# Re-basing the double-buffer semaphores in the feed-forward, projection and output-projection blocks, with a separate clear semaphore in the post-norm

A Trainium2 kernel in raw Bass, reviewed for correctness before it was run.

## The reference

~~~python
import math
import jax, jax.numpy as jnp
from jax import lax
import numpy as np
D_MODEL = 1024
BATCH = 1
SEQ = 512
DEPTH = 2
DEC_BATCH = 8
DEC_SEQ = 16
PAST_LEN = 512
CHUNK = 64
D_MIX = D_MODEL
H_A = 8
HEAD_DIM = 64
N_KV = 2
GROUP = H_A // N_KV
H_IDX = 8
D_IDX = 64
TOPK_MAX = 256
Q_BLOCK = 128
NUM_BUCKETS = 32
MAX_DISTANCE = 128
H_B = 4
DK_B = 64
DV_B = 64
C_CONV = 256
CONV_W = 31
D_FF = 2816
EPS = 1e-6
WIDTH_A = H_A * HEAD_DIM
WIDTH_B = H_B * DV_B
WIDTH_C = C_CONV
SPLIT_SIZES = (H_A * HEAD_DIM, N_KV * HEAD_DIM, N_KV * HEAD_DIM, H_IDX * D_IDX, D_IDX, H_IDX,
               H_B * DK_B, H_B * DK_B, H_B * DV_B, H_B * DV_B, 2 * C_CONV)
D_IN = sum(SPLIT_SIZES)
SPLIT_POINTS = tuple(int(v) for v in np.cumsum(SPLIT_SIZES)[:-1])
kernel_name = "hybrid_stream_dsa_hgrn2_conv_step"
def rms_norm(x, g):
    xf = x.astype(jnp.float32)
    y = xf * lax.rsqrt(jnp.mean(xf * xf, axis=-1, keepdims=True) + EPS)
    return (y * g.astype(jnp.float32)).astype(x.dtype)
def layer_norm(x, g, b):
    xf = x.astype(jnp.float32)
    mu = jnp.mean(xf, axis=-1, keepdims=True)
    xc = xf - mu
    y = xc * lax.rsqrt(jnp.mean(xc * xc, axis=-1, keepdims=True) + EPS)
    return (y * g.astype(jnp.float32) + b.astype(jnp.float32)).astype(x.dtype)
def half_ffn(x, norms, w_gu, w_down):
    h = rms_norm(x, norms[0])
    g, u = jnp.split(h @ w_gu, 2, axis=-1)
    return x + 0.5 * rms_norm((jax.nn.silu(g) * u) @ w_down, norms[1])
def t5_bucket(rel):
    half = NUM_BUCKETS // 2
    max_exact = half // 2
    n = jnp.abs(rel)
    big = max_exact + (jnp.log(jnp.maximum(n, 1).astype(jnp.float32) / max_exact)
                       / math.log(MAX_DISTANCE / max_exact) * (half - max_exact)).astype(jnp.int32)
    big = jnp.minimum(big, half - 1)
    return jnp.where(rel > 0, half, 0) + jnp.where(n < max_exact, n, big)
def dsa_block(q, qi, wi, k, v, ki, q_pos, topk, rel_bias):
    B, Q = q.shape[:2]
    L = k.shape[1]
    idx_logits = jnp.einsum('bqhd,bld->bqhl', qi, ki)
    score = jnp.einsum('bqh,bqhl->bql', wi, jax.nn.relu(idx_logits)).astype(jnp.float32)
    k_pos = jnp.arange(L, dtype=jnp.int32)
    admissible = (k_pos[None, :] // CHUNK) <= (q_pos[:, None] // CHUNK)
    score = jnp.where(admissible[None], score, -jnp.inf)
    _, idx = lax.top_k(score, topk)
    gather = jax.vmap(lambda a, i: a[i])
    k_sel = gather(k, idx)
    v_sel = gather(v, idx)
    valid = (idx // CHUNK) <= (q_pos[None, :, None] // CHUNK)
    bias = rel_bias[t5_bucket(idx - q_pos[None, :, None])].astype(jnp.float32)
    bias = jnp.transpose(bias.reshape(B, Q, topk, N_KV, GROUP), (0, 1, 3, 4, 2))
    s = jnp.einsum('bqhgd,bqjhd->bqhgj', q, k_sel).astype(jnp.float32) * (HEAD_DIM ** -0.5) + bias
    s = jnp.where(valid[:, :, None, None, :], s, -jnp.inf)
    p = jax.nn.softmax(s, axis=-1).astype(v.dtype)
    o = jnp.einsum('bqhgj,bqjhd->bqhgd', p, v_sel)
    return o.reshape(B, Q, WIDTH_A)
def dsa_prompt(q, qi, wi, k, v, ki, rel_bias):
    B, L = q.shape[:2]
    nb = L // Q_BLOCK
    topk = min(TOPK_MAX, L // 4)
    blk = lambda a: jnp.moveaxis(a.reshape(B, nb, Q_BLOCK, *a.shape[2:]), 1, 0)
    pos = jnp.arange(L, dtype=jnp.int32).reshape(nb, Q_BLOCK)
    o = lax.map(lambda xs: dsa_block(xs[0], xs[1], xs[2], k, v, ki, xs[3], topk, rel_bias),
                (blk(q), blk(qi), blk(wi), pos))
    return jnp.moveaxis(o, 0, 1).reshape(B, L, WIDTH_A)
def hgrn_inputs(q_b, f_b, i_b, lb):
    B, L = q_b.shape[:2]
    q = jax.nn.silu(q_b.astype(jnp.float32)).reshape(B, L, H_B, DK_B)
    z = f_b.astype(jnp.float32).reshape(B, L, H_B, DK_B)
    lb = lb.reshape(H_B, DK_B)
    log_f = jnp.logaddexp(jnp.log(lb), jnp.log1p(-lb) + jax.nn.log_sigmoid(z))
    k = (1.0 - lb) * jax.nn.sigmoid(-z)
    i = i_b.astype(jnp.float32).reshape(B, L, H_B, DV_B)
    return q, log_f, k, i
def hgrn_chunk(S, q, log_f, k, i):
    L = q.shape[1]
    A = jnp.cumsum(log_f, axis=1)
    causal = jnp.tril(jnp.ones((L, L), dtype=bool))
    diff = A[:, :, None] - A[:, None, :]
    decay = jnp.exp(jnp.where(causal[None, :, :, None, None], diff, -jnp.inf))
    scores = jnp.einsum('bihk,bijhk,bjhk->bhij', q, decay, k)
    o = (jnp.einsum('bhij,bjhv->bihv', scores, i)
         + jnp.einsum('bihk,bhkv->bihv', q * jnp.exp(A), S))
    A_last = A[:, -1]
    S_new = (jnp.exp(A_last)[..., None] * S
             + jnp.einsum('bjhk,bjhv->bhkv', jnp.exp(A_last[:, None] - A) * k, i))
    return S_new, o
def hgrn_prompt(q, log_f, k, i):
    B, L = q.shape[:2]
    nc = L // CHUNK
    to_chunks = lambda a: jnp.moveaxis(a.reshape(B, nc, CHUNK, *a.shape[2:]), 1, 0)
    S0 = jnp.zeros((B, H_B, DK_B, DV_B), jnp.float32)
    S, o = lax.scan(lambda S, xs: hgrn_chunk(S, *xs), S0,
                    (to_chunks(q), to_chunks(log_f), to_chunks(k), to_chunks(i)))
    return S, jnp.moveaxis(o, 0, 1).reshape(B, L, H_B, DV_B)
def hgrn_output(o, g_b, gnorm, dtype):
    B, L = o.shape[:2]
    on = o * lax.rsqrt(jnp.mean(o * o, axis=-1, keepdims=True) + EPS) * gnorm.astype(jnp.float32)
    out = on * jax.nn.silu(g_b.astype(jnp.float32).reshape(B, L, H_B, DV_B))
    return out.reshape(B, L, WIDTH_B).astype(dtype)
def conformer_conv(glu, buf, conv_w, conv_b, ln_g, ln_b):
    a, gate = jnp.split(glu, 2, axis=-1)
    u = a * jax.nn.sigmoid(gate)
    u_pad = jnp.concatenate([buf.astype(u.dtype), u], axis=1)
    y = lax.conv_general_dilated(u_pad, conv_w[:, None, :].astype(u.dtype), window_strides=(1,),
                                 padding='VALID', dimension_numbers=('NWC', 'WIO', 'NWC'),
                                 feature_group_count=C_CONV) + conv_b
    y = jax.nn.silu(layer_norm(y, ln_g, ln_b))
    return y, u_pad[:, -(CONV_W - 1):]
def token_mixer(h, past, w_in, w_out, rel_bias, lb, gnorm, conv_w, conv_b, ln_g, ln_b):
    B, L, _ = h.shape
    (q_a, k_a, v_a, qi, ki, wi, q_b, f_b, i_b, g_b, glu) = jnp.split(h @ w_in, SPLIT_POINTS, axis=-1)
    q_a = q_a.reshape(B, L, N_KV, GROUP, HEAD_DIM)
    k_a = k_a.reshape(B, L, N_KV, HEAD_DIM)
    v_a = v_a.reshape(B, L, N_KV, HEAD_DIM)
    qi = qi.reshape(B, L, H_IDX, D_IDX)
    wi = wi * (H_IDX ** -0.5)
    qb, log_f, kb, ib = hgrn_inputs(q_b, f_b, i_b, lb)
    if past is None:
        o_a = dsa_prompt(q_a, qi, wi, k_a, v_a, ki, rel_bias)
        S_new, o_b = hgrn_prompt(qb, log_f, kb, ib)
        buf = jnp.zeros((B, CONV_W - 1, C_CONV), h.dtype)
    else:
        k_c, v_c, ki_c, S0, buf = past
        k_all = jnp.concatenate([k_c.astype(k_a.dtype), k_a], axis=1)
        v_all = jnp.concatenate([v_c.astype(v_a.dtype), v_a], axis=1)
        ki_all = jnp.concatenate([ki_c.astype(ki.dtype), ki], axis=1)
        q_pos = k_c.shape[1] + jnp.arange(L, dtype=jnp.int32)
        topk = min(TOPK_MAX, k_all.shape[1] // 4)
        o_a = dsa_block(q_a, qi, wi, k_all, v_all, ki_all, q_pos, topk, rel_bias)
        S_new, o_b = hgrn_chunk(S0.astype(jnp.float32), qb, log_f, kb, ib)
    o_b = hgrn_output(o_b, g_b, gnorm, h.dtype)
    o_c, buf_new = conformer_conv(glu, buf, conv_w, conv_b, ln_g, ln_b)
    mix = jnp.concatenate([o_a.astype(h.dtype), o_b, o_c.astype(h.dtype)], axis=-1) @ w_out
    return mix, (k_a, v_a, ki, S_new.astype(h.dtype), buf_new)
def trunk_layer(x, past, norm_ffn1, ffn1_w_gate_up, ffn1_w_down, norm_mix, w_in, w_out, rel_bias, lb, gnorm,
                conv_w, conv_b, conv_ln_g, conv_ln_b, norm_ffn2, ffn2_w_gate_up, ffn2_w_down):
    x = half_ffn(x, norm_ffn1, ffn1_w_gate_up, ffn1_w_down)
    m, st = token_mixer(rms_norm(x, norm_mix[0]), past, w_in, w_out, rel_bias, lb, gnorm,
                        conv_w, conv_b, conv_ln_g, conv_ln_b)
    x = x + rms_norm(m, norm_mix[1])
    x = half_ffn(x, norm_ffn2, ffn2_w_gate_up, ffn2_w_down)
    return x, st
def setup_inputs(seed: int = 0) -> dict:
    key = jax.random.key(seed)
    ks = jax.random.split(key, 32)
    f32 = jnp.float32
    nrm = lambda k, shape, scale: jax.random.normal(k, shape, f32) * scale
    gain = lambda k, shape: 1.0 + 0.05 * jax.random.normal(k, shape, f32)
    return {
        "x_prompt": nrm(ks[0], (BATCH, SEQ, D_MODEL), 1.0),
        "x_sample": nrm(ks[1], (DEC_BATCH, DEC_SEQ, D_MODEL), 1.0),
        "cache_attn_k": nrm(ks[2], (DEPTH, DEC_BATCH, PAST_LEN, N_KV, HEAD_DIM), 1.0),
        "cache_attn_v": nrm(ks[3], (DEPTH, DEC_BATCH, PAST_LEN, N_KV, HEAD_DIM), 1.0),
        "cache_idx_k": nrm(ks[4], (DEPTH, DEC_BATCH, PAST_LEN, D_IDX), 1.0),
        "state_hgrn": nrm(ks[5], (DEPTH, DEC_BATCH, H_B, DK_B, DV_B), 0.5),
        "state_conv": nrm(ks[6], (DEPTH, DEC_BATCH, CONV_W - 1, C_CONV), 0.5),
        "norm_ffn1": gain(ks[7], (DEPTH, 2, D_MODEL)),
        "ffn1_w_gate_up": nrm(ks[8], (DEPTH, D_MODEL, 2 * D_FF), D_MODEL ** -0.5),
        "ffn1_w_down": nrm(ks[9], (DEPTH, D_FF, D_MODEL), D_FF ** -0.5),
        "norm_mix": gain(ks[10], (DEPTH, 2, D_MODEL)),
        "w_in": nrm(ks[11], (DEPTH, D_MODEL, D_IN), D_MODEL ** -0.5),
        "w_out": nrm(ks[12], (DEPTH, D_MIX, D_MODEL), D_MIX ** -0.5),
        "rel_bias": nrm(ks[13], (NUM_BUCKETS, H_A), 0.5),
        "hgrn_lb_logits": nrm(ks[14], (DEPTH, H_B * DK_B), 1.0),
        "hgrn_gnorm": gain(ks[15], (DEPTH, DV_B)),
        "conv_w": nrm(ks[16], (DEPTH, CONV_W, C_CONV), CONV_W ** -0.5),
        "conv_b": nrm(ks[17], (DEPTH, C_CONV), 0.02),
        "conv_ln_g": gain(ks[18], (DEPTH, C_CONV)),
        "conv_ln_b": nrm(ks[19], (DEPTH, C_CONV), 0.02),
        "norm_ffn2": gain(ks[20], (DEPTH, 2, D_MODEL)),
        "ffn2_w_gate_up": nrm(ks[21], (DEPTH, D_MODEL, 2 * D_FF), D_MODEL ** -0.5),
        "ffn2_w_down": nrm(ks[22], (DEPTH, D_FF, D_MODEL), D_FF ** -0.5),
    }
def reference(x_prompt, x_sample, cache_attn_k, cache_attn_v, cache_idx_k, state_hgrn, state_conv,
              norm_ffn1, ffn1_w_gate_up, ffn1_w_down, norm_mix, w_in, w_out, rel_bias,
              hgrn_lb_logits, hgrn_gnorm, conv_w, conv_b, conv_ln_g, conv_ln_b,
              norm_ffn2, ffn2_w_gate_up, ffn2_w_down):
    p_lb = jax.nn.softmax(hgrn_lb_logits.astype(jnp.float32), axis=0)
    lb_all = jnp.cumsum(p_lb, axis=0)
    lb_all = lb_all - lb_all[0]
    xp, xs = x_prompt, x_sample
    st_prompt = ([], [], [], [], [])
    st_sample = ([], [], [], [], [])
    for l in range(DEPTH):
        params = (norm_ffn1[l], ffn1_w_gate_up[l], ffn1_w_down[l], norm_mix[l], w_in[l], w_out[l], rel_bias,
                  lb_all[l], hgrn_gnorm[l], conv_w[l], conv_b[l], conv_ln_g[l], conv_ln_b[l],
                  norm_ffn2[l], ffn2_w_gate_up[l], ffn2_w_down[l])
        xp, sp = trunk_layer(xp, None, *params)
        past = (cache_attn_k[l], cache_attn_v[l], cache_idx_k[l], state_hgrn[l], state_conv[l])
        xs, ss = trunk_layer(xs, past, *params)
        for j in range(5):
            st_prompt[j].append(sp[j])
            st_sample[j].append(ss[j])
    k_p, v_p, ki_p, s_p, c_p = [jnp.stack(a, axis=0) for a in st_prompt]
    k_s, v_s, ki_s, s_s, c_s = [jnp.stack(a, axis=0) for a in st_sample]
    return (xp, xs, k_p, v_p, ki_p, s_p, c_p, k_s, v_s, ki_s, s_s, c_s)
_drawn_inputs = setup_inputs
def setup_inputs(seed=0):
    import zlib
    import numpy as np
    out = dict(_drawn_inputs(seed))
    spreads = {}
    factors = {'conv_ln_b': 2.763}
    for name, (base, spread) in spreads.items():
        noise = np.random.default_rng([zlib.crc32(name.encode()), seed]).standard_normal(out[name].shape)
        drawn = base * np.exp(spread * noise) if base else spread * noise
        out[name] = __import__('jax').numpy.asarray(drawn.astype(out[name].dtype))
    for name, factor in factors.items():
        out[name] = (out[name] * factor).astype(out[name].dtype)
    return out
~~~

## The kernel before

This version passed the check below.

Parts that the change does not touch are left out, as marked.

~~~python
from contextlib import ExitStack
import concourse.bass as bass
from concourse import mybir
F32 = mybir.dt.float32
I32 = mybir.dt.int32
ALU = mybir.AluOpType
ACT = mybir.ActivationFunctionType
DEPTH, D, DFF = 2, 1024, 2816
SEQ, NS, LS, PAST = 512, 8, 16, 512
TOK = SEQ + NS * LS
HALF = TOK // 2
KD = D // 128
KF = DFF // 128
CHUNK = 64
EPS = 1e-6
NEW = SEQ // 128
TAPS = 31
QI, KI, KA, VA, IB, QA, QB, FB, GB, CA, CG = 0, 4, 5, 6, 7, 9, 13, 15, 17, 19, 21
NPROJ = 23
TOPK_P, TOPK_S = SEQ // 4, (PAST + LS) // 4
LALL = PAST + LS
TAKEN = -3.0e38
BARRED = -1.0e30
MASKED = float(2.0 ** 100)
WI_SCALE = 8 ** -0.5
REL0 = PAST + LS - 1
NREL = 656
P_GAIN = {"ffn1": (0, 8), "mix": (16, 24), "ffn2": (32, 40)}
P_TAP, P_CB, P_LNG, P_LNB, P_GN = 48, 48 + 2 * TAPS, 50 + 2 * TAPS, 52 + 2 * TAPS, 54 + 2 * TAPS
NPAR = P_GN + 1
C_ID, C_BLK, C_WSEL, C_ROW, C_HEAD, C_BM = 0, 128, 256, 1280, 2304, 2432
NCONST = 2440
def build(nc, ins, outs):
    stack = ExitStack()
    with stack:
        def sb(name, shape, dt=F32):
            return stack.enter_context(nc.sbuf_tensor(name, shape, dt))
        all_sems = []
        def sem(name):
            s = stack.enter_context(nc.semaphore(name))
            all_sems.append(s)
            return s
        x = sb("x", [128, KD, TOK])
        h = sb("h", [128, KD, TOK])
# ... lines 45 to 54 left out
        ps = stack.enter_context(nc.psum_tensor("ps", [128, 8, 512], F32))
        mix = h
        act_t, proj = big, big
        ident = cst[:, C_ID:C_ID + 128]
# ... lines 59 to 63 left out
        class Carve:
            def __init__(self, at=0):
                self.at = at
            def __call__(self, *shape):
# ... lines 68 to 73 left out
                if len(shape) == 1:
                    return v
                names = "abcd"[:len(shape)]
                return v.rearrange(f"p ({' '.join(names)}) -> p {' '.join(names)}",
                                   **dict(zip(names, shape)))
        carve = Carve()
        y = carve(KD, TOK)
        dw = carve(2, KF, 128)
        sqb = carve(2, TOK)
        ssum = carve(TOK)
        rs = carve(TOK)
        sg = carve(2, TOK)
        def halves(view):
            return view.rearrange("p (a n) -> p a n", a=2)
        gw_in = [sem(f"gw_in{j}") for j in range(2)]
        dw_in = [sem(f"dw_in{j}") for j in range(2)]
        stored = sem("stored")
        par_in = sem("par_in")
        const_in, table_ready, table_out, toep_in, ones_ready = (
            sem("const_in"), sem("table_ready"), sem("table_out"), sem("toep_in"), sem("ones_ready"))
        lb_step, table_mm, x_in, lb_exp = sem("lb_step"), sem("table_mm"), sem("x_in"), sem("lb_exp")
        t_rel = arena[0:32, 0:8]
        t_hot = arena[0:32, 8:8 + NREL]
# ... lines 97 to 108 left out
                sp.dma_start(ins["table"], t_neg.unsqueeze(1).to_broadcast([8, 128, NREL])).then_inc(table_out, 16)
                sp.wait_ge(table_out, 16)
                table = ins["table"]
                sp.dma_start(toep[:], bass.AP(tensor=table.tensor, offset=REL0 - (SEQ - 128),
                                              ap=[[NREL - 1, 128], [128 * NREL, 8], [1, 512]])).then_inc(toep_in, 16)
                for hd in range(8):
                    sp.dma_start(toeps[16 * hd:16 * hd + 16, :],
                                 bass.AP(tensor=table.tensor, offset=hd * 128 * NREL + REL0 - PAST,
                                         ap=[[NREL - 1, 16], [1, LALL]])).then_inc(toep_in, 16)
                sp.wait_ge(toep_in, 16 * 9)
                sp.wait_ge(x_in, 16)
            @block.tensor
            def _(pe):
                pe.wait_ge(const_in, 80)
                for c in range(2):
                    pe.matmul(ps[0:8, c, 0:NREL // 2], t_rel, t_hot[:, c * (NREL // 2):(c + 1) * (NREL // 2)],
                              start=True, stop=True).then_inc(table_mm, 1)
            @block.scalar
            def _(act):
                for c in range(2):
                    act.wait_ge(table_mm, c + 1)
                    act.activation(t_neg[:, c * (NREL // 2):(c + 1) * (NREL // 2)], ps[0:8, c, 0:NREL // 2],
                                   ACT.Copy, scale=8.0).then_inc(table_ready, 1)
                act.wait_ge(lb_step, 3)
                act.activation(t_lbe[:, 0:4], t_lbe[:, 4:8], ACT.Exp).then_inc(lb_exp, 1)
            @block.gpsimd
            def _(pool):
                pool.memset(ones[:], 1.0).then_inc(ones_ready, 1)
            @block.vector
            def _(dve):
                dve.wait_ge(const_in, 80)
                l0, l1 = t_lbe[:, 0:2], t_lbe[:, 2:4]
                dve.tensor_tensor(t_lbm[:, 0:2], l0, l1, ALU.max).then_inc(lb_step, 1)
                dve.wait_ge(lb_step, 1)
                dve.tensor_tensor(t_lbe[:, 4:6], l0, t_lbm[:, 0:2], ALU.subtract).then_inc(lb_step, 1)
                dve.tensor_tensor(t_lbe[:, 6:8], l1, t_lbm[:, 0:2], ALU.subtract).then_inc(lb_step, 1)
                dve.wait_ge(lb_exp, 1)
                dve.tensor_tensor(t_lbm[:, 0:2], l0, l1, ALU.add).then_inc(lb_step, 1)
                dve.wait_ge(lb_step, 4)
                dve.reciprocal(t_lbm[:, 2:4], t_lbm[:, 0:2]).then_inc(lb_step, 1)
                dve.wait_ge(lb_step, 5)
                dve.tensor_tensor(t_lbe[:, 4:6], l0, t_lbm[:, 2:4], ALU.mult).then_inc(lb_step, 1)
                dve.tensor_tensor(t_lbe[:, 6:8], l1, t_lbm[:, 2:4], ALU.mult).then_inc(lb_step, 1)
                dve.wait_ge(lb_step, 7)
                dve.tensor_tensor(t_lb[:, 2:4], t_lbe[:, 4:6], t_lbe[:, 6:8], ALU.add).then_inc(lb_step, 1)
                dve.tensor_tensor(lb_all[:, 0, 0:2], t_lbe[:, 4:6], t_lbe[:, 4:6], ALU.subtract).then_inc(lb_step, 1)
                dve.wait_ge(lb_step, 8)
                dve.tensor_tensor(lb_all[:, 1, 0:2], t_lb[:, 2:4], t_lbe[:, 4:6], ALU.subtract).then_inc(lb_step, 1)
                dve.wait_ge(lb_step, 10)
                dve.tensor_scalar(lb_all[:, :, 2:4], lb_all[:, :, 0:2], -1.0, 1.0, ALU.mult, ALU.add).then_inc(lb_step, 1)
        def clear(sems):
            with nc.Block() as block:
                @block.sync
                def _(sp):
                    for s in sems:
                        sp.sem_clear(s)
        def ones_sum(pe, bank, view, done):
            for a in range(2):
                mm = pe.matmul(ps[:, bank + a, 0:HALF], ones[:], view[:, a * HALF:(a + 1) * HALF],
                               start=True, stop=True)
            mm.then_inc(done, 1)
        def prenorm(tag):
            squared, summed, total, root, rsqrt, h_ready = (
                sem(f"{tag}_{n}") for n in ("squared", "summed", "total", "root", "rsqrt", "h_ready"))
            def act_part(act):
                for k in range(KD):
                    if k >= 2:
                        act.wait_ge(summed, k)
                    act.activation(sqb[:, k % 2], x[:, k], ACT.Square).then_inc(squared, 1)
                act.wait_ge(total, 1)
                act.activation(halves(rs), ps[:, 0:2, 0:HALF], ACT.Sqrt, bias=EPS, scale=1.0 / D).then_inc(root, 1)
            def pe_part(pe):
                pe.wait_ge(summed, KD + 1)
                ones_sum(pe, 0, ssum, total)
            def dve_part(dve, gain):
                dve.memset(ssum, 0.0).then_inc(summed, 1)
                for k in range(KD):
                    dve.wait_ge(squared, k + 1)
                    dve.wait_ge(summed, k + 1)
                    dve.tensor_tensor(ssum, ssum, sqb[:, k % 2], ALU.add).then_inc(summed, 1)
                dve.wait_ge(root, 1)
                dve.reciprocal(rs, rs).then_inc(rsqrt, 1)
                dve.wait_ge(rsqrt, 1)
                for k in range(KD):
                    dve.scalar_tensor_tensor(out=h[:, k], in0=x[:, k], scalar=par[:, gain + k:gain + k + 1],
                                             in1=rs, op0=ALU.mult, op1=ALU.mult).then_inc(h_ready, 1)
            return act_part, pe_part, dve_part, h_ready
        def postnorm(tag, factor):
            y_done, evac, squared, summed, total, root, rsqrt, scaled, added = (
                sem(f"{tag}_{n}") for n in ("y_done", "y_copied", "y_squared", "y_summed", "y_total",
                                            "y_root", "y_rsqrt", "y_scaled", "x_added"))
            yv = y.rearrange("p (i j) n -> p i j n", j=2)
            def act_tile(act, i, j):
                act.wait_ge(y_done, i * 2 + (j + 1))
                act.wait_ge(summed, i * 2 + j)
                act.activation(halves(sqb[:, j]), ps[:, 4 * j:4 * j + 2, 0:HALF], ACT.Square).then_inc(squared, 1)
            def dve_tile(dve, i, j):
                dve.wait_ge(y_done, i * 2 + (j + 1))
                dve.wait_ge(squared, i * 2 + (j + 1))
                dve.tensor_copy(halves(yv[:, i, j, :]), ps[:, 4 * j:4 * j + 2, 0:HALF]).then_inc(evac, 1)
                dve.wait_ge(summed, i * 2 + (j + 1))
                dve.tensor_tensor(ssum, ssum, sqb[:, j], ALU.add).then_inc(summed, 1)
            def act_end(act):
                act.wait_ge(total, 1)
                act.activation(halves(rs), ps[:, 2:4, 0:HALF], ACT.Sqrt, bias=EPS / factor ** 2,
                               scale=1.0 / (D * factor ** 2)).then_inc(root, 1)
            def dve_end(dve, gain):
                dve.wait_ge(root, 1)
                dve.reciprocal(rs, rs).then_inc(rsqrt, 1)
                dve.wait_ge(rsqrt, 1)
                dve.wait_ge(evac, KD)
                for k in range(KD):
                    dve.scalar_tensor_tensor(out=y[:, k], in0=y[:, k], scalar=par[:, gain + k:gain + k + 1],
                                             in1=rs, op0=ALU.mult, op1=ALU.mult).then_inc(scaled, 1)
                for k in range(KD):
                    dve.wait_ge(scaled, k + 1)
                    dve.tensor_tensor(x[:, k], x[:, k], y[:, k], ALU.add).then_inc(added, 1)
            def pe_end(pe):
                pe.wait_ge(summed, KD + 1)
                ones_sum(pe, 2, ssum, total)
            return act_tile, act_end, dve_tile, dve_end, pe_end, y_done, evac, summed
        def ffn(l, tag, wgu, wd, gw0, dw0, after):
            act_pre, pe_pre, dve_pre, h_ready = prenorm(tag)
            act_tile, act_end, dve_tile, dve_end, pe_end, y_done, y_copied, y_summed = postnorm(tag, 0.5)
            gu_done, silu_ready, act_ready, ss_ready = (
                sem(f"{tag}_{n}") for n in ("gu_done", "silu_ready", "act_ready", "ss_ready"))
            act_v = act_t[:, 0:KF].rearrange("p (i j) n -> p i j n", j=2)
            wgu_v = wgu.rearrange("l (i j) p n -> l i j p n", j=2)
            wd_v = wd.rearrange("l (i j) p n -> l i j p n", j=2)
            with nc.Block() as block:
                @block.sync
                def _(sp):
                    for j in range(2):
                        sp.dma_start(dw[:, j], wd_v[l, 0, j]).then_inc(dw_in[j], 16)
                    with sp.Fori(0, KF // 2 - 1) as i:
                        for j in range(2):
                            sp.wait_ge(gu_done, i * 2 + (j + 1))
                            sp.dma_start(gw[:, j], wgu_v[l, i + 1, j]).then_inc(gw_in[j], 16)
                    after(sp, gu_done, KF)
                    with sp.Fori(0, KD // 2 - 1) as i:
                        for j in range(2):
                            sp.wait_ge(y_done, i * 2 + (j + 1))
                            sp.dma_start(dw[:, j], wd_v[l, i + 1, j]).then_inc(dw_in[j], 16)
                @block.tensor
                def _(pe):
                    pe_pre(pe)
                    pe.wait_ge(h_ready, KD)
                    with pe.Fori(0, KF // 2) as i:
                        for j in range(2):
                            pe.wait_ge(gw_in[j], i * 16 + (8 * gw0 + 16))
                            pe.wait_ge(act_ready, i * 2 + j)
                            for k in range(KD):
                                for u in range(2):
                                    for a in range(2):
                                        mm = pe.matmul(ps[:, 4 * j + 2 * u + a, 0:HALF],
                                                       gw[:, j, k, 128 * u:128 * u + 128],
                                                       h[:, k, a * HALF:(a + 1) * HALF],
                                                       start=(k == 0), stop=(k == KD - 1))
                            mm.then_inc(gu_done, 1)
                    pe.wait_ge(act_ready, KF + 1)
                    pe.wait_ge(ss_ready, 1)
                    with pe.Fori(0, KD // 2) as i:
                        for j in range(2):
                            pe.wait_ge(dw_in[j], i * 16 + (8 * dw0 + 16))
                            pe.wait_ge(y_summed, i * 2 + j)
                            for k in range(KF):
                                for a in range(2):
                                    mm = pe.matmul(ps[:, 4 * j + a, 0:HALF], dw[:, j, k],
                                                   act_t[:, k, a * HALF:(a + 1) * HALF],
                                                   start=(k == 0), stop=(k == KF - 1))
                            mm.then_inc(y_done, 1)
                    pe_end(pe)
                @block.scalar
                def _(act):
                    act_pre(act)
                    with act.Fori(0, KF // 2) as i:
                        for j in range(2):
                            act.wait_ge(gu_done, i * 2 + (j + 1))
                            act.wait_ge(act_ready, i * 2 + j)
                            act.activation(halves(sg[:, j]), ps[:, 4 * j:4 * j + 2, 0:HALF],
                                           ACT.Silu).then_inc(silu_ready, 1)
                    with act.Fori(0, KD // 2) as i:
                        for j in range(2):
                            act_tile(act, i, j)
                    act_end(act)
                @block.vector
                def _(dve):
                    dve_pre(dve, P_GAIN[tag][0])
                    dve.sem_inc(act_ready, 1)
                    with dve.Fori(0, KF // 2) as i:
                        for j in range(2):
                            dve.wait_ge(silu_ready, i * 2 + (j + 1))
                            dve.tensor_tensor(halves(act_v[:, i, j, :]), halves(sg[:, j]),
                                              ps[:, 4 * j + 2:4 * j + 4, 0:HALF], ALU.mult).then_inc(act_ready, 1)
                    dve.memset(ssum, 0.0).then_inc(y_summed, 1)
                    dve.sem_inc(ss_ready, 1)
                    with dve.Fori(0, KD // 2) as i:
                        for j in range(2):
                            dve_tile(dve, i, j)
                    dve_end(dve, P_GAIN[tag][1])
        def projections(l, gw0):
            act_pre, pe_pre, dve_pre, h_ready = prenorm("proj")
            done, copied_a, copied_d = sem("proj_done"), sem("proj_copied_act"), sem("proj_copied_dve")
            w = ins["w_in"].rearrange("l (i j) p n -> l i j p n", j=2)
            pv = proj[:].rearrange("p (i j c) n -> p i j c n", j=2, c=2)
            with nc.Block() as block:
                @block.sync
                def _(sp):
                    with sp.Fori(0, 5) as i:
                        for j in range(2):
                            sp.wait_ge(done, i * 2 + (j + 1))
                            sp.dma_start(gw[:, j], w[l, i + 1, j]).then_inc(gw_in[j], 16)
                    for j in range(2):
                        sp.wait_ge(done, 11 + j)
                        sp.dma_start(gw[:, j], ins["w_out"][l, j]).then_inc(gw_in[j], 16)
                def tiles(pe, j, n):
                    for k in range(KD):
                        for c in range(n):
                            for a in range(2):
                                mm = pe.matmul(ps[:, 4 * j + 2 * c + a, 0:HALF],
                                               gw[:, j, k, 128 * c:128 * c + 128],
                                               h[:, k, a * HALF:(a + 1) * HALF],
                                               start=(k == 0), stop=(k == KD - 1))
                    mm.then_inc(done, 1)
                @block.tensor
                def _(pe):
                    pe_pre(pe)
                    pe.wait_ge(h_ready, KD)
                    with pe.Fori(0, 5) as i:
                        for j in range(2):
                            pe.wait_ge(gw_in[j], i * 16 + (8 * gw0 + 16))
                            pe.wait_ge(copied_a, i * 2 + j)
                            pe.wait_ge(copied_d, i * 2 + j)
                            tiles(pe, j, 2)
                    for j in range(2):
                        pe.wait_ge(gw_in[j], 80 + 8 * gw0 + 16)
                        pe.wait_ge(copied_a, 10 + j)
                        pe.wait_ge(copied_d, 10 + j)
                        tiles(pe, j, 2 - j)
                @block.scalar
                def _(act):
                    act_pre(act)
                    act.sem_inc(copied_a, 1)
                    with act.Fori(0, 6) as i:
                        for j in range(2):
                            act.wait_ge(done, i * 2 + (j + 1))
                            act.activation(halves(pv[:, i, j, 0, :]), ps[:, 4 * j:4 * j + 2, 0:HALF],
                                           ACT.Copy).then_inc(copied_a, 1)
                @block.vector
                def _(dve):
                    dve_pre(dve, P_GAIN["mix"][0])
                    dve.sem_inc(copied_d, 1)
                    with dve.Fori(0, 5) as i:
                        for j in range(2):
                            dve.wait_ge(done, i * 2 + (j + 1))
                            dve.tensor_copy(halves(pv[:, i, j, 1, :]), ps[:, 4 * j + 2:4 * j + 4, 0:HALF]).then_inc(copied_d, 1)
                    dve.wait_ge(done, 11)
                    dve.tensor_copy(halves(pv[:, 5, 0, 1, :]), ps[:, 2:4, 0:HALF]).then_inc(copied_d, 1)
        def output_projection(l, gw0, after):
            act_tile, act_end, dve_tile, dve_end, pe_end, y_done, y_copied, y_summed = postnorm("mix", 1.0)
            w = ins["w_out"]
            with nc.Block() as block:
                @block.sync
                def _(sp):
                    for j in range(2):
                        sp.wait_ge(y_done, 2 * j + 2)
                        sp.dma_start(gw[:, j], w[l, j + 2]).then_inc(gw_in[j], 16)
                    after(sp, y_done, KD)
                @block.tensor
                def _(pe):
                    for d in range(KD):
                        s = d // 2
                        if d % 2 == 0:
                            pe.wait_ge(gw_in[s % 2], 8 * gw0 + 16 * (s // 2) + 16)
                        pe.wait_ge(y_summed, d)
                        for k in range(KD):
                            for a in range(2):
                                mm = pe.matmul(ps[:, 4 * (d % 2) + a, 0:HALF],
                                               gw[:, s % 2, k, 128 * (d % 2):128 * (d % 2) + 128],
                                               mix[:, k, a * HALF:(a + 1) * HALF],
                                               start=(k == 0), stop=(k == KD - 1))
                        mm.then_inc(y_done, 1)
                    pe_end(pe)
                @block.scalar
                def _(act):
                    with act.Fori(0, KD // 2) as i:
                        for j in range(2):
                            act_tile(act, i, j)
                    act_end(act)
                @block.vector
                def _(dve):
                    dve.memset(ssum, 0.0).then_inc(y_summed, 1)
                    with dve.Fori(0, KD // 2) as i:
                        for j in range(2):
                            dve_tile(dve, i, j)
                    dve_end(dve, P_GAIN["mix"][1])
        def flat(view):
            return view.rearrange("p a n -> p (a n)")
        def keys_of(t):
            return 128 * (t + 1), 64 * t * (t + 1)
        keep = Carve()
        tok = keep(5, 384)
        vnew = keep(NS, 128)
        msk = keep(1280)
        msk_s = keep(LALL)
        kid = keep(TOK)
        wi_t = keep(5, 8)
        kept = keep.at
        NIDX = 24
        lbc = sb("lbc", [128, 4])
        def select_and_convolve(l):
            carve = Carve(kept)
            rb = carve(3, LALL)
            wall = carve(NS, 128)
            icb = carve(2, PAST)
            up = carve(2, SEQ + TAPS - 1)
            us = carve(2, NS, LS + TAPS - 1)
            dg = carve(8, 128)
            yc = carve(2, TOK)
            top8 = carve(4, 8)
            sqc = proj[:, CG:CG + 2]
            qis = proj[:, NPROJ, 0:512].rearrange("p (b n) -> p b n", b=NS)
            mean, crs = proj[:, CA], proj[:, CA + 1]
            (tok_mm, vnew_mm, wall_mm, tok_ready, vnew_ready, wall_ready, kid_ready, logits, relu_done, weighed,
             mixed, barred, scored, topped, replaced, masks, ic_in, gate_sig, glu_ready, conv_in, padded,
             diag_ready, tap_done, conv_done, yc_ready, mean_mm, mean_ready, centred, csq_ready, cvar_mm, croot,
             crsqrt, cnorm, conv_out) = (
                sem(f"sel_{n}") for n in (
                    "tok_mm", "vnew_mm", "wall_mm", "tok_ready", "vnew_ready", "wall_ready", "kid_ready", "logits",
                    "relu_done", "weighed", "mixed", "barred", "scored", "topped", "replaced", "masks", "ic_in",
                    "gate_sig", "glu_ready", "conv_in", "padded", "diag_ready", "tap_done", "conv_done", "yc_ready",
                    "mean_mm", "mean_ready", "centred", "csq_ready", "cvar_mm", "croot", "crsqrt", "cnorm",
                    "conv_out"))
            ic_in1, qis_ready = sem("sel_ic_in1"), sem("sel_qis_ready")
            ic_sems = [ic_in, ic_in1]
            units = [(t, hd) for t in range(1, NEW) for hd in range(8)]
            rows = [(msk[:, keys_of(t)[1]:keys_of(t)[1] + keys_of(t)[0]], TOPK_P) for t in range(1, NEW)]
            rows.append((msk_s, TOPK_S))
            rounds = max(-(-k // 8) for _, k in rows)
            with nc.Block() as block:
                @block.sync
                def _(sp):
                    for g in range(2):
                        sp.dma_start(us[:, g, :, 0:TAPS - 1], ins["cb"][l, :, g]).then_inc(conv_in, 16)
                    for b in range(NS):
                        if b >= 2:
                            sp.wait_ge(logits, NIDX + b - 1)
                        sp.dma_start(icb[:, b % 2], ins["ic"][l, b]).then_inc(ic_sems[b % 2], 16)
                    for n, c in enumerate((KA, VA, KI)):
                        sp.dma_start(outs["kvi"][l, n], proj[:, c]).then_inc(conv_out, 16)
                    sp.wait_ge(padded, 1)
                    sp.wait_ge(glu_ready, 4)
                    sp.wait_ge(conv_in, 32)
                    sp.dma_start(outs["conv_p"][l], up[:, :, SEQ:]).then_inc(conv_out, 16)
                    sp.dma_start(outs["conv_s"][l], us[:, :, :, LS:]).then_inc(conv_out, 16)
                    sp.wait_ge(conv_out, 80)
                @block.gpsimd
                def _(pool):
                    pool.memset(up[:, :, 0:TAPS - 1], 0.0).then_inc(padded, 1)
                    for g in range(2):
                        pool.wait_ge(gate_sig, g + 1)
                        pool.tensor_tensor(up[:, g, TAPS - 1:], proj[:, CA + g, 0:SEQ], proj[:, CG + g, 0:SEQ],
                                           ALU.mult).then_inc(glu_ready, 1)
                        pool.tensor_tensor(us[:, g, :, TAPS - 1:],
                                           proj[:, CA + g, SEQ:].rearrange("p (b i) -> p b i", b=NS),
                                           proj[:, CG + g, SEQ:].rearrange("p (b i) -> p b i", b=NS),
                                           ALU.mult).then_inc(glu_ready, 1)
                    for g in range(2):
                        for w in range(TAPS):
                            n = g * TAPS + w
                            if n >= 8:
                                pool.wait_ge(tap_done, n - 7)
                            c = P_TAP + g * TAPS + w
                            pool.tensor_scalar(dg[:, n % 8], ident, par[:, c:c + 1], None, ALU.mult).then_inc(diag_ready, 1)
                    for g in range(2):
                        pool.wait_ge(mean_ready, 1)
                        pool.tensor_tensor(yc[:, g], yc[:, g], mean, ALU.subtract).then_inc(centred, 1)
                    for g in range(2):
                        pool.wait_ge(crsqrt, 1)
                        pool.wait_ge(centred, g + 1)
# ... lines 489 to 562 left out
                def _(act):
# ... lines 564 to 596 left out
                    for g in range(2):
                        act.wait_ge(cnorm, g + 1)
                        act.activation(mix[:, 6 + g], yc[:, g], ACT.Silu, bias=par[:, P_LNB + g:P_LNB + g + 1],
                                       scale=par[:, P_LNG + g:P_LNG + g + 1]).then_inc(conv_done, 1)
                @block.vector
# ... lines 602 to 654 left out
        def attend(l):
# ... lines 656 to 665 left out
            (bias_ready, s_done, low_ready, exp_done, recip_ready, p_ready, turned, pt_ready, pv_done, o_copied, kc_in0,
             kc_in1) = (sem(f"att_{n}") for n in (
                 "bias_ready", "s_done", "low_ready", "exp_done", "recip_ready", "p_ready", "turned", "pt_ready",
                 "pv_done", "o_copied", "cache_in0", "cache_in1"))
            qas_ready = sem("att_qas_ready")
            kc_sems = [kc_in0, kc_in1, sem("att_cache_in2")]
            NPU = 32
            units = [("p", t, hd) for t in range(NEW) for hd in range(8)] + [("s", b, 0) for b in range(NS)]
            NU = len(units)
            with nc.Block() as block:
# ... lines 676 to 690 left out
                def scores(pe, u):
# ... lines 692 to 695 left out
                    if kind == "p":
                        r, g = 64 * (hd // 4), hd % 4
                        keys, _ = keys_of(t)
                        pe.matmul(ps[:, q, 0:keys], proj[r:r + 64, QA + g, 128 * t:128 * t + 128],
                                  proj[r:r + 64, KA, 0:keys], start=True, stop=True).then_inc(s_done, 1)
                        return
                    b = t
                    new = slice(SEQ + LS * b, SEQ + LS * b + LS)
# ... lines 704 to 727 left out
                def values(pe, u):
                    kind, t, hd = units[u]
                    pe.wait_ge(pt_ready, u + 1)
                    if kind == "p":
# ... lines 732 to 737 left out
                        mm.then_inc(pv_done, 1)
                        return
                    b = t
                    if b == 0:
# ... lines 742 to 784 left out
                def _(dve):
# ... lines 786 to 808 left out
                    for u in range(NU + 1):
# ... lines 810 to 813 left out
                        if u >= 3 and (u - 3) % 8 == 7 and (u - 3) < NPU:
                            t = (u - 3) // 8
                            dve.wait_ge(pv_done, 8 * t + 8)
                            dve.tensor_copy(mix[:, 0:4, 128 * t:128 * t + 128],
                                            ps[:, 7, :].rearrange("p (g i) -> p g i", g=4)).then_inc(o_copied, 1)
                    dve.wait_ge(pv_done, NU)
                    dve.tensor_copy(mix[:, 0:4, SEQ:].rearrange("p g (b i) -> p g b i", b=NS),
                                    ps[:, 7, :].rearrange("p (b g i) -> p g b i", b=NS, g=4)).then_inc(o_copied, 1)
        def recur(l):
# ... lines 823 to 839 left out
            (s0_in, q_act, sig_f, sig_k, gate_act, lb_ready, f_ready, k_ready, level_mm, scored, folded_q, folded_k,
             folded_t, im_ready, kst_mm, kst_ready, u_mm, u_ready, state, new_scaled, new_ready, o_mm, o_copied,
             o_squared, osum_mm, oroot, orsqrt, o_normed, mixed, saved) = (sem(f"rec_{n}") for n in (
                 "s0_in", "q_act", "sig_f", "sig_k", "gate_act", "lb_ready", "f_ready", "k_ready", "level_mm",
                 "scored", "folded_q", "folded_k", "folded_t", "im_ready", "kst_mm", "kst_ready", "u_mm", "u_ready",
# ... lines 845 to 850 left out
            NP = len(prods)
            def fold_count(i):
                return 1 + min(i, 4) + 2 * max(i - 4, 0)
            with nc.Block() as block:
                @block.sync
# ... lines 856 to 970 left out
                def _(dve):
# ... lines 972 to 1033 left out
                    dve.wait_ge(u_ready, 4)
                    dve.sem_inc(state, 1)
                    for c in range(8):
                        dve.wait_ge(state, 2 * c + 2)
# ... lines 1038 to 1061 left out
                    dve.wait_ge(gate_act, 1)
                    dve.tensor_tensor(flat(mix[:, 4:6]), flat(o), flat(gate), ALU.mult).then_inc(mixed, 1)
        def mixer(l):
            select_and_convolve(l)
            attend(l)
            recur(l)
        def load_pairs(w, l, n0):
            def after(sp, done, n):
                for j in range(2):
                    sp.wait_ge(done, n - 1 + j)
                    sp.dma_start(gw[:, j], w[l, n0 + j]).then_inc(gw_in[j], 16)
            return after
        clear(all_sems)
        with nc.Fori(0, DEPTH) as l:
# ... lines 1076 to 1093 left out
def _constants(np):
# ... lines 1095 to 1112 left out
    for t in range(NREL):
        rel = t - REL0
        b = sum(abs(rel) >= s for s in starts) - 1
        hot[b + (16 if rel > 0 else 0), t] = 1.0
    return c.astype(np.float32), lv, hot.astype(np.float32)
def kernel(**inputs):
    import numpy as np
# ... lines 1120 to 1125 left out
    def chan(a, n):
        return np.moveaxis(a.reshape(a.shape[:-1] + (n, 128)), -1, -2)
    def pairs(w):
        l, _, n = w.shape
        return np.ascontiguousarray(w.reshape(l, KD, 128, n // 256, 256).transpose(0, 3, 2, 1, 4)).reshape(
            l, n // 256, 128, KD * 256)
    def gate_up(w):
        g, u = w[:, :, :DFF].reshape(DEPTH, D, KF, 128), w[:, :, DFF:].reshape(DEPTH, D, KF, 128)
        return pairs(np.stack([g, u], 3).reshape(DEPTH, D, 2 * DFF))
    def down(w):
        return np.ascontiguousarray(w.reshape(DEPTH, KF, 128, KD, 128).transpose(0, 3, 2, 1, 4)).reshape(
            DEPTH, KD, 128, KF * 128)
    heads = np.concatenate([np.r_[64 * g:64 * g + 64, 64 * (4 + g):64 * (4 + g) + 64] for g in range(4)])
    w_in = v["w_in"]
# ... lines 1140 to 1174 left out
    for name, a in arrays.items():
        args[f"in_{name}"] = np.ascontiguousarray(a)
        dt = _mybir.dt.from_np(args[f"in_{name}"].dtype)
        ins[name] = nc.dram_tensor(f"in_{name}", args[f"in_{name}"].shape, dt, kind="ExternalInput").ap()
    ins["table"] = nc.dram_tensor("bias_table", (8, 128, NREL), _mybir.dt.float32, kind="Internal").ap()
    for name, shape in shapes.items():
        outs[name] = nc.dram_tensor(f"out_{name}", shape, _mybir.dt.float32, kind="ExternalOutput").ap()
# ... lines 1182 to 1186 left out
    def states(s):
        s = s.reshape(DEPTH, 2, 64, -1, 2, 2, 64)
        s = np.stack([s[:, r_, :, :, :, r_] for r_ in range(2)], 1)
        return s.transpose(0, 3, 4, 1, 2, 5).reshape(DEPTH, -1, 4, 64, 64)
    cp = r["out_conv_p"].transpose(0, 3, 2, 1).reshape(DEPTH, 1, TAPS - 1, 256)
    cs = r["out_conv_s"].transpose(0, 3, 4, 2, 1).reshape(DEPTH, NS, TAPS - 1, 256)
    c = np.ascontiguousarray
    return (c(xo[:SEQ]).reshape(1, SEQ, D), c(xo[SEQ:]).reshape(NS, LS, D),
            c(kp[:, 0]).reshape(DEPTH, 1, SEQ, 2, 64), c(kp[:, 1]).reshape(DEPTH, 1, SEQ, 2, 64),
            c(kp[:, 2, :, :64]).reshape(DEPTH, 1, SEQ, 64), states(r["out_hgrn_p"]), c(cp),
# ... lines 1197 to 1199 left out
~~~

## The change

Each two-slot pipeline now starts with two free-slot credits on its semaphore, so tile n waits for n + 1 and no wait is for zero. The post-norm accumulator gets its own `cleared` semaphore, and `dve_start` hands out the two credits only once the memset of `ssum` has landed. `ss_ready` then becomes unnecessary, because the first down-projection tile already waits for a credit. The buffering depth and the arithmetic stay as they were.

~~~diff
--- before.py
+++ after.py
@@ -193,22 +193,26 @@
                     dve.scalar_tensor_tensor(out=h[:, k], in0=x[:, k], scalar=par[:, gain + k:gain + k + 1],
                                              in1=rs, op0=ALU.mult, op1=ALU.mult).then_inc(h_ready, 1)
             return act_part, pe_part, dve_part, h_ready
         def postnorm(tag, factor):
-            y_done, evac, squared, summed, total, root, rsqrt, scaled, added = (
-                sem(f"{tag}_{n}") for n in ("y_done", "y_copied", "y_squared", "y_summed", "y_total",
+            y_done, evac, squared, cleared, summed, total, root, rsqrt, scaled, added = (
+                sem(f"{tag}_{n}") for n in ("y_done", "y_copied", "y_squared", "y_cleared", "y_summed", "y_total",
                                             "y_root", "y_rsqrt", "y_scaled", "x_added"))
             yv = y.rearrange("p (i j) n -> p i j n", j=2)
             def act_tile(act, i, j):
                 act.wait_ge(y_done, i * 2 + (j + 1))
-                act.wait_ge(summed, i * 2 + j)
+                act.wait_ge(summed, i * 2 + (j + 1))
                 act.activation(halves(sqb[:, j]), ps[:, 4 * j:4 * j + 2, 0:HALF], ACT.Square).then_inc(squared, 1)
             def dve_tile(dve, i, j):
                 dve.wait_ge(y_done, i * 2 + (j + 1))
                 dve.wait_ge(squared, i * 2 + (j + 1))
                 dve.tensor_copy(halves(yv[:, i, j, :]), ps[:, 4 * j:4 * j + 2, 0:HALF]).then_inc(evac, 1)
-                dve.wait_ge(summed, i * 2 + (j + 1))
+                dve.wait_ge(summed, i * 2 + (j + 2))
                 dve.tensor_tensor(ssum, ssum, sqb[:, j], ALU.add).then_inc(summed, 1)
+            def dve_start(dve):
+                dve.memset(ssum, 0.0).then_inc(cleared, 1)
+                dve.wait_ge(cleared, 1)
+                dve.sem_inc(summed, 2)
             def act_end(act):
                 act.wait_ge(total, 1)
                 act.activation(halves(rs), ps[:, 2:4, 0:HALF], ACT.Sqrt, bias=EPS / factor ** 2,
                                scale=1.0 / (D * factor ** 2)).then_inc(root, 1)
@@ -223,16 +227,16 @@
                 for k in range(KD):
                     dve.wait_ge(scaled, k + 1)
                     dve.tensor_tensor(x[:, k], x[:, k], y[:, k], ALU.add).then_inc(added, 1)
             def pe_end(pe):
-                pe.wait_ge(summed, KD + 1)
+                pe.wait_ge(summed, KD + 2)
                 ones_sum(pe, 2, ssum, total)
-            return act_tile, act_end, dve_tile, dve_end, pe_end, y_done, evac, summed
+            return act_tile, act_end, dve_start, dve_tile, dve_end, pe_end, y_done, summed
         def ffn(l, tag, wgu, wd, gw0, dw0, after):
             act_pre, pe_pre, dve_pre, h_ready = prenorm(tag)
-            act_tile, act_end, dve_tile, dve_end, pe_end, y_done, y_copied, y_summed = postnorm(tag, 0.5)
-            gu_done, silu_ready, act_ready, ss_ready = (
-                sem(f"{tag}_{n}") for n in ("gu_done", "silu_ready", "act_ready", "ss_ready"))
+            act_tile, act_end, dve_start, dve_tile, dve_end, pe_end, y_done, y_summed = postnorm(tag, 0.5)
+            gu_done, silu_ready, act_ready = (
+                sem(f"{tag}_{n}") for n in ("gu_done", "silu_ready", "act_ready"))
             act_v = act_t[:, 0:KF].rearrange("p (i j) n -> p i j n", j=2)
             wgu_v = wgu.rearrange("l (i j) p n -> l i j p n", j=2)
             wd_v = wd.rearrange("l (i j) p n -> l i j p n", j=2)
             with nc.Block() as block:
@@ -255,23 +259,22 @@
                     pe.wait_ge(h_ready, KD)
                     with pe.Fori(0, KF // 2) as i:
                         for j in range(2):
                             pe.wait_ge(gw_in[j], i * 16 + (8 * gw0 + 16))
-                            pe.wait_ge(act_ready, i * 2 + j)
+                            pe.wait_ge(act_ready, i * 2 + (j + 1))
                             for k in range(KD):
                                 for u in range(2):
                                     for a in range(2):
                                         mm = pe.matmul(ps[:, 4 * j + 2 * u + a, 0:HALF],
                                                        gw[:, j, k, 128 * u:128 * u + 128],
                                                        h[:, k, a * HALF:(a + 1) * HALF],
                                                        start=(k == 0), stop=(k == KD - 1))
                             mm.then_inc(gu_done, 1)
-                    pe.wait_ge(act_ready, KF + 1)
-                    pe.wait_ge(ss_ready, 1)
+                    pe.wait_ge(act_ready, KF + 2)
                     with pe.Fori(0, KD // 2) as i:
                         for j in range(2):
                             pe.wait_ge(dw_in[j], i * 16 + (8 * dw0 + 16))
-                            pe.wait_ge(y_summed, i * 2 + j)
+                            pe.wait_ge(y_summed, i * 2 + (j + 1))
                             for k in range(KF):
                                 for a in range(2):
                                     mm = pe.matmul(ps[:, 4 * j + a, 0:HALF], dw[:, j, k],
                                                    act_t[:, k, a * HALF:(a + 1) * HALF],
@@ -283,9 +286,9 @@
                     act_pre(act)
                     with act.Fori(0, KF // 2) as i:
                         for j in range(2):
                             act.wait_ge(gu_done, i * 2 + (j + 1))
-                            act.wait_ge(act_ready, i * 2 + j)
+                            act.wait_ge(act_ready, i * 2 + (j + 1))
                             act.activation(halves(sg[:, j]), ps[:, 4 * j:4 * j + 2, 0:HALF],
                                            ACT.Silu).then_inc(silu_ready, 1)
                     with act.Fori(0, KD // 2) as i:
                         for j in range(2):
@@ -293,16 +296,15 @@
                     act_end(act)
                 @block.vector
                 def _(dve):
                     dve_pre(dve, P_GAIN[tag][0])
-                    dve.sem_inc(act_ready, 1)
+                    dve.sem_inc(act_ready, 2)
                     with dve.Fori(0, KF // 2) as i:
                         for j in range(2):
                             dve.wait_ge(silu_ready, i * 2 + (j + 1))
                             dve.tensor_tensor(halves(act_v[:, i, j, :]), halves(sg[:, j]),
                                               ps[:, 4 * j + 2:4 * j + 4, 0:HALF], ALU.mult).then_inc(act_ready, 1)
-                    dve.memset(ssum, 0.0).then_inc(y_summed, 1)
-                    dve.sem_inc(ss_ready, 1)
+                    dve_start(dve)
                     with dve.Fori(0, KD // 2) as i:
                         for j in range(2):
                             dve_tile(dve, i, j)
                     dve_end(dve, P_GAIN[tag][1])
@@ -336,37 +338,37 @@
                     pe.wait_ge(h_ready, KD)
                     with pe.Fori(0, 5) as i:
                         for j in range(2):
                             pe.wait_ge(gw_in[j], i * 16 + (8 * gw0 + 16))
-                            pe.wait_ge(copied_a, i * 2 + j)
-                            pe.wait_ge(copied_d, i * 2 + j)
+                            pe.wait_ge(copied_a, i * 2 + (j + 1))
+                            pe.wait_ge(copied_d, i * 2 + (j + 1))
                             tiles(pe, j, 2)
                     for j in range(2):
                         pe.wait_ge(gw_in[j], 80 + 8 * gw0 + 16)
-                        pe.wait_ge(copied_a, 10 + j)
-                        pe.wait_ge(copied_d, 10 + j)
+                        pe.wait_ge(copied_a, 11 + j)
+                        pe.wait_ge(copied_d, 11 + j)
                         tiles(pe, j, 2 - j)
                 @block.scalar
                 def _(act):
                     act_pre(act)
-                    act.sem_inc(copied_a, 1)
+                    act.sem_inc(copied_a, 2)
                     with act.Fori(0, 6) as i:
                         for j in range(2):
                             act.wait_ge(done, i * 2 + (j + 1))
                             act.activation(halves(pv[:, i, j, 0, :]), ps[:, 4 * j:4 * j + 2, 0:HALF],
                                            ACT.Copy).then_inc(copied_a, 1)
                 @block.vector
                 def _(dve):
                     dve_pre(dve, P_GAIN["mix"][0])
-                    dve.sem_inc(copied_d, 1)
+                    dve.sem_inc(copied_d, 2)
                     with dve.Fori(0, 5) as i:
                         for j in range(2):
                             dve.wait_ge(done, i * 2 + (j + 1))
                             dve.tensor_copy(halves(pv[:, i, j, 1, :]), ps[:, 4 * j + 2:4 * j + 4, 0:HALF]).then_inc(copied_d, 1)
                     dve.wait_ge(done, 11)
                     dve.tensor_copy(halves(pv[:, 5, 0, 1, :]), ps[:, 2:4, 0:HALF]).then_inc(copied_d, 1)
         def output_projection(l, gw0, after):
-            act_tile, act_end, dve_tile, dve_end, pe_end, y_done, y_copied, y_summed = postnorm("mix", 1.0)
+            act_tile, act_end, dve_start, dve_tile, dve_end, pe_end, y_done, y_summed = postnorm("mix", 1.0)
             w = ins["w_out"]
             with nc.Block() as block:
                 @block.sync
                 def _(sp):
@@ -379,9 +381,9 @@
                     for d in range(KD):
                         s = d // 2
                         if d % 2 == 0:
                             pe.wait_ge(gw_in[s % 2], 8 * gw0 + 16 * (s // 2) + 16)
-                        pe.wait_ge(y_summed, d)
+                        pe.wait_ge(y_summed, d + 1)
                         for k in range(KD):
                             for a in range(2):
                                 mm = pe.matmul(ps[:, 4 * (d % 2) + a, 0:HALF],
                                                gw[:, s % 2, k, 128 * (d % 2):128 * (d % 2) + 128],
@@ -396,9 +398,9 @@
                             act_tile(act, i, j)
                     act_end(act)
                 @block.vector
                 def _(dve):
-                    dve.memset(ssum, 0.0).then_inc(y_summed, 1)
+                    dve_start(dve)
                     with dve.Fori(0, KD // 2) as i:
                         for j in range(2):
                             dve_tile(dve, i, j)
                     dve_end(dve, P_GAIN["mix"][1])
~~~

## The check

The check is the build for the chip, then a run in the instruction-level simulator with its race detector on. The run must end, and the outputs must be finite and agree with the reference within bounds. The ways it can end:

A. it passes
B. a data race: two accesses to the same memory (SBUF, PSUM or DRAM) that nothing orders, a PSUM bank conflict among them
C. a semaphore race: a wait that different increments can meet, or an increment or clear that is not ordered with a wait and can change what the wait sees
D. deadlock or hang: instructions wait on each other for ever, whether the build finds the cycle, the simulator stops, or the run times out
E. NaN or inf turns up in an output or on the way
F. wrong values: finite, but they differ from the reference by more than the check allows
G. a read of memory that was never written or still holds another tile's data, or an access out of bounds
H. the build refuses the kernel: no space, an operand or instruction that the hardware rules do not allow, or a check of the builder such as low-precision accumulation
I. the chip stops the program with an error

## The review, before the run

The change touches only semaphores, so the main risks are an off-by-one in a credit count, a lost ordering edge, and a build refusal.

**`act_ready` in `ffn`.** DVE gives 2, then 22 products give 1 each, for a total of 24.
- PE tile n waits for n + 1, so n − 1 products are complete. Products 0..n−2 include the last user of the same four banks.
- The old form started at 1 and waited for n, which is the same edge.
- ACT uses the same count before it overwrites `sg[:, j]`, whose last reader is product n − 2.
- `pe.wait_ge(act_ready, KF + 2)` asks for 24, which is exactly reachable.
- Tiles 0 and 1 need only the initial `sem_inc`. PE has already passed `h_ready >= KD`, so the Sqrt read of banks 0–1 is finished.

**`summed` in `postnorm`.** `dve_start` clears `ssum`, waits for `cleared`, then adds 2. Eight adds bring it to 10.
- DVE add n waits for n + 2, meaning all n earlier adds are complete. The read-modify-write chain on `ssum` is ordered, and the memset precedes it through `dve.wait_ge(cleared, 1)` in the same stream.
- ACT tile n waits for n + 1, so add n − 2 has finished reading `sqb[:, j]`.
- PE tile n waits for n + 1, so add n − 2 is complete. It follows the evacuation copy of tile n − 2, which itself waited for `squared`. The banks are therefore free of both readers, with the same edge as before.
- `pe_end` waits for `KD + 2` = 10, which is the last add. It writes banks 2–3, which the down-projection tiles (banks 0, 1, 4, 5) do not use.

**Removal of `ss_ready`.** The first down tile now waits for `y_summed >= 1`, which only `dve_start` can supply, after the whole product loop. That is at least as strong as the old pair. No cycle arises, because `dve_start` depends only on the products and the memset, and the products do not depend on any down tile.

**`output_projection`.** Tile d waits for `y_summed >= d + 1`, unrolled over 8 tiles with the same count. PE tile 0 now waits for the DVE memset, which depends on nothing in PE.

**`copied_a` and `copied_d` in `projections`.** Each starts at 2. The ten loop tiles wait for n + 1.
- The tail waits for 11 and 12. Value 11 needs copies 0..8 and value 12 needs copies 0..9, so tiles 10 and 11 wait for the users of their banks two tiles back.
- DVE provides 2 + 10 = 12 before its last copy, so tile 11 is not starved. That last copy depends only on `done >= 11`.

**Semaphore races.** Each changed semaphore has one incrementing engine. For `summed`, the sequencer's `sem_inc` comes after the memset has completed, and add 0 comes after it. For the other three, the `sem_inc` precedes the engine increments in program order, as it did before.

**Python plumbing.** Ten semaphores are unpacked from ten names in matching order. `postnorm` returns eight values and both callers unpack eight in the same order. `y_copied` has no visible user in the callers, and `dve_end` still reaches `evac` by closure.

**Clearing between layers.** `y_cleared` is made by `sem`, so it enters `all_sems`. The loop body is hidden, but any clear of `all_sems` that served the old post-norm semaphores covers the new one.

**Semaphore supply.** Three `cleared` are added and two `ss_ready` removed, a net of +1. The visible code makes roughly 150, against the 256 on the core, of which some are reserved.

**Numerics, shapes and memory.** No operand, shape, dtype or arithmetic instruction changes. `ssum` is still cleared before its first add.

The place that deserves the least trust is `dve_start`: a new semaphore whose per-layer clear is out of view, and a `sem_inc` by 2 where the visible code used only 1. A stale `cleared` on the second layer would unorder the memset from the first add, but every other semaphore there would be stale as well.

A 89%, B 3%, C 3%, D 2%, E 0.3%, F 0.7%, G 0.3%, H 1.5%, I 0.2%.

Forecast: A.

## The result

The version passed the check.

## An earlier try

An earlier version of this change failed with a semaphore race:

~~~text
SemaphoreRace: PE (I-395) waits for semaphore $124 ffn1_y_summed >= 1, which can be met by DVE (I-618) (incremented it to 1) and also by DVE (I-619) (incremented it to 2): on hardware the wait may pass after either.
~~~

From that version to this one:

~~~diff
--- before.py
+++ after.py
@@ -188,35 +188,36 @@
                     dve.tensor_tensor(ssum, ssum, sqb[:, k % 2], ALU.add).then_inc(summed, 1)
                 dve.wait_ge(root, 1)
                 dve.reciprocal(rs, rs).then_inc(rsqrt, 1)
                 dve.wait_ge(rsqrt, 1)
                 for k in range(KD):
                     dve.scalar_tensor_tensor(out=h[:, k], in0=x[:, k], scalar=par[:, gain + k:gain + k + 1],
                                              in1=rs, op0=ALU.mult, op1=ALU.mult).then_inc(h_ready, 1)
             return act_part, pe_part, dve_part, h_ready
         def postnorm(tag, factor):
-            y_done, evac, squared, summed, total, root, rsqrt, scaled, added = (
-                sem(f"{tag}_{n}") for n in ("y_done", "y_copied", "y_squared", "y_summed", "y_total",
+            y_done, evac, squared, cleared, summed, total, root, rsqrt, scaled, added = (
+                sem(f"{tag}_{n}") for n in ("y_done", "y_copied", "y_squared", "y_cleared", "y_summed", "y_total",
                                             "y_root", "y_rsqrt", "y_scaled", "x_added"))
             yv = y.rearrange("p (i j) n -> p i j n", j=2)
             def act_tile(act, i, j):
                 act.wait_ge(y_done, i * 2 + (j + 1))
                 act.wait_ge(summed, i * 2 + (j + 1))
                 act.activation(halves(sqb[:, j]), ps[:, 4 * j:4 * j + 2, 0:HALF], ACT.Square).then_inc(squared, 1)
             def dve_tile(dve, i, j):
                 dve.wait_ge(y_done, i * 2 + (j + 1))
                 dve.wait_ge(squared, i * 2 + (j + 1))
                 dve.tensor_copy(halves(yv[:, i, j, :]), ps[:, 4 * j:4 * j + 2, 0:HALF]).then_inc(evac, 1)
                 dve.wait_ge(summed, i * 2 + (j + 2))
                 dve.tensor_tensor(ssum, ssum, sqb[:, j], ALU.add).then_inc(summed, 1)
             def dve_start(dve):
-                dve.memset(ssum, 0.0).then_inc(summed, 1)
-                dve.sem_inc(summed, 1)
+                dve.memset(ssum, 0.0).then_inc(cleared, 1)
+                dve.wait_ge(cleared, 1)
+                dve.sem_inc(summed, 2)
             def act_end(act):
                 act.wait_ge(total, 1)
                 act.activation(halves(rs), ps[:, 2:4, 0:HALF], ACT.Sqrt, bias=EPS / factor ** 2,
                                scale=1.0 / (D * factor ** 2)).then_inc(root, 1)
             def dve_end(dve, gain):
                 dve.wait_ge(root, 1)
                 dve.reciprocal(rs, rs).then_inc(rsqrt, 1)
                 dve.wait_ge(rsqrt, 1)
                 dve.wait_ge(evac, KD)
~~~

## Which parts matter

Each of these was run through the same check:

- the change without its part at lines 345 to 360 (from `pe.wait_ge(copied_a, 10 + j)`) of the kernel before: passed the check

## Why

Every changed count keeps the ordering edge it had before. The one counter whose starting credits depend on an engine instruction receives them in a single step.

**`dve_start` and `summed`.** This is the riskiest place, and the earlier try decides it.
- There, `dve.memset(ssum, 0.0).then_inc(summed, 1)` was followed by `dve.sem_inc(summed, 1)`. From zero, each adds one.
- `pe.wait_ge(y_summed, i * 2 + (j + 1))` asks for 1 at i = 0, j = 0. The detector reported that this wait "can be met by DVE (I-618) (incremented it to 1) and also by DVE (I-619) (incremented it to 2)".
- The memset signals on completion, while the sequencer issues its own increment without waiting for the memset. Nothing ordered the two, so a wait for 1 did not say which had happened.
- In the passing version the memset signals `cleared`, DVE waits for it, and `dve.sem_inc(summed, 2)` alone takes the counter from 0 to 2. Waits for 1 and 2 have one possible source, and that source comes after the clear.

From 2 upward, add n waits for n + 2, so all n earlier adds are complete and each later value has one source. The eight adds end at 10, which is the `KD + 2` in `pe_end`. Had the credits been 1 with the waits as they are, add 0 would wait for a value only it could supply, and DVE would hang (not run).

**Slot reuse in post-norm.** PE tile n waits for n + 1, which means adds 0 to n − 2 are done. Add n − 2 waited for `squared`, and the evacuation copy precedes it on the same engine, so the two banks are free. ACT's wait protects `sqb[:, j]` in the same way. Leaving the PE wait at its old value with two credits would require only n − 2 adds, and the tile could overwrite a bank still being read (not run).

**`act_ready`.** Two credits plus 22 products make 24, which is `KF + 2`. The credits come before every product, because product 0 waits for `silu_ready`, and that activation needs a credit first. `ss_ready` is no longer needed: the first down tile needs `y_summed >= 1`, which only `dve_start` supplies.

**`copied_a` and `copied_d`.** Two credits with loop waits of n + 1 and tail waits of 11 and 12 keep two tiles in flight. One partial run bears on this. It left lines 345 to 360 as they were, so the tail waits stayed at `10 + j` and both `sem_inc` calls at 1, while the loop waits were raised.
- Loop tile n then needed n copies rather than n − 1. That is stricter, but copy n − 1 needs only tile n − 1, so no cycle forms.
- The tail kept its old, correct pairing.
- That mix passed, so this part is not needed to pass the check. By counting, its absence removes the overlap in the loop; no timing is shown.

**What the evidence does not settle.**
- The lines that clear semaphores between layers are left out. The pass is consistent with `cleared` being reset, but does not show how.
- Whether the earlier race could have changed a value is not shown. Add 0 already needed the count of 2, which took both increments.

## On a chip

No chip run is shown. The Trainium skill's page "Trainium Kernel Development and Optimization" says compute semaphores increment by 1, and this code uses `sem_inc` by 2; the build and the simulator accept that, but nothing shown tests it on silicon. The order inside `dve_start` rests on an increment attached to the memset, which the skill's page "PSUM — Partial Sum Buffer" describes as firing on completion, unlike one on a sequencer instruction.

## The review in hindsight

The forecast was right. The deciding step was in the semaphore-race paragraph: "the sequencer's `sem_inc` comes after the memset has completed, and add 0 comes after it." The earlier try failed at exactly this point, and the review named `dve_start` as the place of least trust.

The counts hold: 24 for `act_ready`, 10 for `summed`, and 11 and 12 for the projection tail.

One weakness is that it opened the race paragraph with "Each changed semaphore has one incrementing engine". One engine is not enough, since the earlier try also incremented only from DVE and still raced. The sentence about completion carries the argument, and the review did not say that the single step of 2 leaves waits for 1 and 2 with one source. The partial run also shows that the projection credits and tail waits could keep their old values beside the raised loop waits and still pass, a margin the review did not discuss.

## What to carry to other kernels

When a semaphore is given starting credits, list every increment that can reach each waited value. An engine instruction's completion increment and a sequencer `sem_inc` that follows it with no wait or explicit drain between are unordered even on one engine, and the race detector refuses a wait that either can meet. Let the engine instruction signal its own semaphore, wait for it, then grant the credits, as this version does in one increment. When credits and waits move together, recount both: too few credits may leave a tighter pipeline that still passes, as in the partial run, or a hang (not run), while too many can free a slot early (not run).
